# A change to a kernel

A Trainium2 kernel in raw Bass. Each change is traced through the code before it is run; then its result is given, and at the end why.

## The inputs

From the reference program:

~~~python
D_MODEL = 1024
BATCH = 1
SEQ = 512
DEPTH = 1
N_META = 16
EPS = 1e-6
D_FF = 2816
MLA_HEADS = 8
MLA_Q_RANK = 256
MLA_KV_RANK = 128
MLA_NOPE = 64
MLA_ROPE = 32
MLA_V = 64
ROPE_THETA = 10000.0
Q_BLOCK = 128
GDN_HEADS = 8
GDN_DK = 64
GDN_DV = 64
CONV_K = 4
CHUNK = 64
SPLITS = (MLA_Q_RANK, MLA_KV_RANK, MLA_ROPE,
          GDN_HEADS * GDN_DK, GDN_HEADS * GDN_DK, GDN_HEADS * GDN_DV,
          GDN_HEADS, GDN_HEADS, GDN_HEADS * GDN_DV,
          D_MODEL, D_MODEL)
D_IN = sum(SPLITS)
GDN_CONV_CH = 2 * GDN_HEADS * GDN_DK + GDN_HEADS * GDN_DV
HEAD_DIM = 64
D_MIX = D_MODEL
A_HEADS = D_MIX // 2 // HEAD_DIM
A_KV = A_HEADS // 4
B_HEADS = D_MIX // 2 // HEAD_DIM
B_KV = B_HEADS // 4
D_A = A_HEADS * HEAD_DIM
D_B = B_HEADS * HEAD_DIM
KV_A = A_KV * HEAD_DIM
KV_B = B_KV * HEAD_DIM
N_HEADS_TOTAL = A_HEADS + B_HEADS
SWA_WINDOW = 128
ATTN_BLOCK = 128
CMP_LEN = 32
CMP_STRIDE = 16
CMP_HIDDEN = 256
SEL_LEN = 64
SEL_TOPK = 16
NSA_WINDOW = 512
NSA_Q_CHUNK = 32
def setup_inputs(seed=0):
    out = dict(first_inputs(seed))
    for name, value in second_inputs(seed + 1).items():
        if name != "x":
            out[name + "_2"] = value
    return out
def setup_inputs(seed=0):
    import zlib
    import numpy as np
    out = dict(_drawn_inputs(seed))
    spreads = {}
    factors = {'ffn1_norm': 5.821,
     'mix_norm': 4.563,
     'q_norm': 8.0,
     'kv_norm': 8.0,
     'gdn_norm': 7.908,
     'ffn2_norm': 7.483,
     'final_norm': 2.902,
     'b_ada_2': 8.0,
     'norm_gain_2': 5.818,
     'b_nsa_gate_2': 8.0,
     'q_gain_a_2': 8.0,
     'k_gain_a_2': 8.0,
     'sinks_2': 49.783,
     'q_gain_b_2': 8.0,
     'k_gain_cmp_2': 8.0,
     'k_gain_sel_2': 8.0,
     'k_gain_win_2': 8.0,
     'cmp_pos_k_2': 8.0,
     'cmp_pos_v_2': 3.282,
     'w_cmp_k1_2': 5.766,
     'w_cmp_k2_2': 5.322,
     'rel_bias_2': 4.322}
    for name, (base, spread) in spreads.items():
        noise = np.random.default_rng([zlib.crc32(name.encode()), seed]).standard_normal(out[name].shape)
        drawn = base * np.exp(spread * noise) if base else spread * noise
        out[name] = __import__('jax').numpy.asarray(drawn.astype(out[name].dtype))
    for name, factor in factors.items():
        out[name] = (out[name] * factor).astype(out[name].dtype)
    return out
~~~

## The kernel

This version passes the check below. Parts that the changes do not touch are left out, as marked.

~~~python
import math
from contextlib import ExitStack
import numpy as np
import concourse.bass as bass
from concourse import mybir
P = 128
D_MODEL, SEQ, N_META, D_FF = 1024, 512, 16, 2816
EPS = 1e-6
KD = D_MODEL // P
T1 = N_META + SEQ
HT = T1 // 2
NH = 8
# ... lines 13 to 19 stand in the diff
PAD = NCH * CH - T1
NU = 4 * NCH
# ... lines 22 to 25 left out
NCMP = 31
NEG = -1.0e30
SLOT = 2048
# ... lines 29 to 35 left out
START = {}
_n = 0
for _name, _c, _ in STREAM:
    START[_name] = _n
# ... lines 40 to 61 left out
def build(nc, io):
# ... lines 63 to 70 left out
    def size(shape):
        n = 4
        for s in shape[1:]:
            n *= s
        return (n + 31) // 32 * 32
# ... lines 76 to 80 left out
    H = place("H", [P, KD, T1])
# ... lines 82 to 93 left out
    NSINK = place("NSINK", [P, NH])
    SNK = place("SNK", [P, 2 * NH])
    KEEP = place("KEEP", [P, T1])
    arena = top[0]
    SIZES = {}
    def region(start, *items):
        off, out = start, []
        for name, shape, dtype in items:
            out.append(at(name, shape, dtype, off))
            off += size(shape)
            assert off <= 229344, (name, off)
        return out + [off]
    U3 = [P, NU, CH]
    UH, UL, a_u = region(arena, ("UH", [P, KD, T1], f32r), ("UL", [P, KD, T1], f32r))
# ... lines 108 to 119 stand in the diff
        ("ADA", [P, 2, D_MODEL], f32), ("SILUC", [P, D_MODEL], f32), ("JUNK", [P, D_MODEL], f32),
        ("SILUT", [P, D_MODEL], f32))
    GHS, GLS, _ = region(a_u + size([P, T1]) + size([P, 48]), ("GHS", [P, FHALF, SEQ], f32r), ("GLS", [P, FHALF, SEQ], f32r))
    REV = TAB[0:16, TABS["oh"]:TABS["oh"] + 383]
    NROW = NCH * CH
    PR, CT, CTT, CHI, CLO, CF, a_w1 = region(
        a_u, ("PR", [P, 4, T1], f32), ("CT", [P, 2, T1], f32), ("CTT", [P, 2, T1], f32),
        ("CHI", [P, 3, T1], f32r), ("CLO", [P, 3, T1], f32r), ("CF", [P, 3, T1], f32))
    RQ, RK, _ = region(a_u + 8 * size([P, T1]) + size([P, 3, T1]), ("RQ", [P, T1], f32), ("RK", [P, T1], f32))
# ... lines 129 to 137 left out
    CHM, _ = region(a_qk, ("CHM", [P, 2, P], f32r))
# ... lines 139 to 142 left out
    GSQ, _ = region(a_tr - size([P, 8, T1]), ("GSQ", [P, 8, T1], f32))
    TR, a_prc = region(a_tr, ("TR", [40, 4, NROW], f32))
    EU, _ = region(a_tr, ("EU", U3, f32))
    PRC, GPB, _ = region(a_prc, ("PRC", [P, 12, NROW], f32), ("GPB", [P, NU], f32))
# ... lines 147 to 153 left out
    VTANH, _ = region(arena + 2 * size(U3), ("VTANH", [P, 4, T1], f32))
# ... lines 155 to 158 left out
    VN, _ = region(a_qk + 3 * size(U3), ("VN", [P, 2, 4, CH], f32))
    UL2, UH2, _ = region(a_prc + 12 * size([P, NROW]) - 2 * size([P, KD, SEQ]), ("UL2", [P, KD, SEQ], f32r),
                         ("UH2", [P, KD, SEQ], f32r))
    GOH, GOL, OSQ, OR, ZT, _ = region(
# ... lines 163 to 170 left out
    W1K, _ = region(a_v + 13 * size([P, SEQ]), ("W1K", [P, 16, 256], f32))
    W1V, _ = region(a_oc - size([P, QT, SEQ]) - size([P, 16, 256]), ("W1V", [P, 16, 256], f32))
    XP, _ = region(a_oc - size([P, QT, SEQ]), ("XP", [P, 2, 16, 64], f32))
    HTN, HCT, _ = region(a_oc, ("HTN", [P, 256], f32), ("HCT", [P, 256], f32))
    CPT, _ = region(a_oc, ("CPT", [NCMP, 2, NH, P], f32))
# ... lines 176 to 179 left out
    KSQ, KRS, BONR, PSH, PSL, _ = region(a_psq, ("KSQ", [P, 32], f32), ("KRS", [P, 32], f32), ("BONR", [P, P], f32r),
                                         ("PSH", [P, 2, SEQ], f32r), ("PSL", [P, 2, SEQ], f32r))
    PSQ, PRS = (TAB[:, TABS[x]:TABS[x] + 2 * SEQ].rearrange("p (a b) -> p a b", a=2) for x in ("cos", "lvl"))
    CPB, _ = region(a_v, ("CPB", [P, 4 * NH, NCMP], f32))
    YH, YL, _ = region(arena, ("YH", [P, KD, SEQ], f32r), ("YL", [P, KD, SEQ], f32r))
    PB2, PTS2, NM2, RS2, RI2, NMF, YW, _ = region(
# ... lines 186 to 188 left out
    OB, YF, _ = region(a_v, ("OB", [P, SEQ], f32), ("YF", [P, SEQ], f32))
    DSB = KEEP[:, 0:SEQ]
    RIX = PSQ[:, 0, :]
    PS = ctx.enter_context(nc.psum_tensor("PS", [P, 8, 512], f32))
# ... lines 193 to 197 left out
    IDENT, ONES, BONES = tab("ident"), tab("ones"), tab("bones")
# ... lines 199 to 236 left out
    mm_done, evac = sem("chunk_multiplied"), sem("chunk_evacuated")
    eps_rdy, dve_chain, act_chain = sem("constants_ready"), sem("vector_chain"), sem("scalar_chain")
    sq_rdy, ss_done, rstd_rdy = sem("squares_ready"), sem("square_sums_done"), sem("rstd_ready")
# ... lines 240 to 242 left out
    tanh_rdy, silu_rdy = sem("tanh_ready"), sem("silu_ready")
    gh_rdy, gl_rdy = sem("hidden_hi_ready"), sem("hidden_lo_ready")
# ... lines 245 to 267 left out
    st_rdy, ws_ps, vn_rdy, sa_ps, o_ps, o_ev = (sem(x) for x in (
# ... lines 269 to 290 left out
    sum_rdy, fsum, p_hi, p_lo, p_mm, snap, comb = (sem(x) for x in (
        "lower_weight_sums_ready", "whole_weight_sums_ready", "piece_hi_ready", "piece_lo_ready", "product_multiplied", "product_copied",
        "products_combined"))
    xn_rdy, fd_rdy, fs_rdy, f_hi, f_lo = (sem(x) for x in (
# ... lines 295 to 297 left out
    class Chain:
        def __init__(self, eng, s):
            self.eng, self.s, self.n, self.add = eng, s, 0, 0
        def __call__(self, ins):
            self.n += 1
            ins.then_inc(self.s, 1)
            self.eng.wait_ge(self.s, self.n + self.add)
# ... lines 305 to 308 left out
    def stream(eng, name, body, straight=False, first=0):
        n0, count = START[name], COUNT[name]
        at_ = ORDER.index(name)
        after = chunk_width(ORDER[at_ + 1], 0) if at_ + 1 < len(ORDER) else 0
        head = 2 if n0 == 0 else first
        def one(j):
            n = n0 + j
            body(n, j, n // 2, n % 2, chunk_width(name, (j + 1) % 2) if j + 1 < count else after)
        if straight:
            head = count
        for j in range(head):
            one(j)
        trips = (count - head - 1) // 2
        if trips > 1:
            with eng.Fori(0, trips) as i:
                for s in range(2):
                    n = n0 + head + s
                    body(2 * i + n, 2 * i + head + s, i + n // 2, n % 2,
                         chunk_width(name, (head + s + 1) % 2))
            done = head + 2 * trips
        else:
            done = head
        for j in range(done, count):
            one(j)
# ... lines 333 to 335 left out
    HS = SEQ // 2
# ... lines 337 to 339 left out
    def last_down(f, half, j):
        return f == 1 and half == 1 and isinstance(j, int) and j == KD - 1
    ROUND = {0: 0, 1: 1, 2: 2, 3: 3, 5: 4}
    NORMS = [(0, T1), (0, T1), (N_META, SEQ), (N_META, SEQ), (N_META, SEQ), (N_META, SEQ)]
    def factors(v):
        return KEEP if v in (0, 1, 2, 5) else RSTD
    def parts(v):
# ... lines 347 to 360 stand in the diff
    def seven(n):
        return isinstance(n, int) and n in SEVEN
    def ends_run(n):
        return n + 1 not in SEVEN
# ... lines 365 to 379 stand in the diff
        elif isinstance(n, int) and n - 2 in SEVEN:
# ... lines 381 to 388 stand in the diff
            t, n = divmod(b * UB + r, NCH)
# ... lines 390 to 399 left out
    def head_pairs():
        out = []
        for qi in range(QT):
            for b, kind in enumerate(("A", "sel", "win")):
                for j in range(4):
                    first = max(qi - 1, 0) if kind == "A" else 0
# ... lines 406 to 435 left out
    def _(sp):
        sp.dma_start(COL[:, :], io["cols"]).then_inc(col_ld, 16)
# ... lines 438 to 440 left out
        load_h(sp, 1)
        sp.dma_start(TAB[:, 0:TABS["cos"]], io["tabs"][:, 0:TABS["cos"]]).then_inc(ones_ld, 16)
        def load(name):
            def body(n, j, turn, slot, nxt):
                if isinstance(n, int) and n == 0:
                    return
                if isinstance(n, int) and n - 2 in SEVEN:
# ... lines 448 to 453 stand in the diff
                sp.dma_start(RAW[:, slot, 0:w], src).then_inc(raw_ld[slot], 16)
                if isinstance(n, int) and n == 1:
                    sp.dma_start(RELB[:, :], io["rel"]).then_inc(tab_ld, 16)
                    sp.dma_start(TAB[:, TABS["cos"]:], io["tabs"][:, TABS["cos"]:]).then_inc(tab_ld, 16)
            return body
        def spread_rows():
            sp.wait_ge(gt_d, 6)
            sp.dma_start(io["rows"][0], RW[B8, 0, :]).then_inc(row_st, 16)
            sp.dma_start(io["rows"][1], RW[A8, 1, :]).then_inc(row_st, 16)
            sp.wait_ge(row_st, 32)
            for i, (t, landed) in enumerate(((EU, kx_ld), (QX, qx_ld))):
                if i:
                    sp.wait_ge(kn_ps, 4)
# ... lines 467 to 479 left out
        for j in range(4):
            sp.wait_ge(evac, n0 + j + 1)
            sp.dma_start(io["out"][2 * j:2 * j + 2].rearrange("k p t -> p k t"),
                         H[:, 2 * j:2 * j + 2, N_META:T1]).then_inc(out_st, 16)
        sp.wait_ge(out_st, 64)
    @block.gpsimd
    def _(pool):
# ... lines 487 to 489 left out
        pool.wait_ge(xn_rdy, KD)
        G2(form(3), form(0), form(7), ALU.subtract).then_inc(fs_rdy, 1)
        pool.wait_ge(fd_rdy, 2)
        G2(form(6), form(2), form(1), ALU.subtract).then_inc(fs_rdy, 1)
# ... lines 494 to 509 left out
        for b in range(NB):
            G2(units(EU, b), units(EU, b), decay(b), ALU.subtract).then_inc(px_d, 1)
# ... lines 512 to 515 left out
        for b in range(NB):
            G2(units(IX, b), units(QX, b), decay(b), ALU.subtract).then_inc(px_d, 1)
# ... lines 518 to 529 left out
        for x, k in enumerate((3, 4, 5, 6, 7, 0, 1, 2)):
# ... lines 531 to 538 left out
            G1(gained, H[:, k, N_META:T1], col(GAIN[2], k), None, ALU.mult).then_inc(px_d, 1)
            pool.wait_ge(px_d, 39 + x)
            G2(UL2[:, k, :], gained, UH2[:, k, :].bitcast(f32), ALU.subtract).then_inc(ul_rdy, 1)
# ... lines 542 to 561 left out
        def gated(y, f, qi, ys):
# ... lines 563 to 565 left out
            G2(YL[:, f:f + 4, sl], tiles4(y[:, :]), YH[:, f:f + 4, sl].bitcast(f32), ALU.subtract).then_inc(ot_lo, 1)
# ... lines 567 to 579 left out
    def _(pe):
        mm = nc.tensor.matmul
        def mm3(out, slot, c, hi, lo, first, last, w=P):
            mm(out, WHI[:, slot, c:c + w], hi, start=first, stop=False)
            mm(out, WLO[:, slot, c:c + w], hi, start=False, stop=False)
            return mm(out, WHI[:, slot, c:c + w], lo, start=False, stop=last)
# ... lines 586 to 588 left out
        def square_sums(v):
            c0, w = NORMS[v]
            if v in SUMMED:
                turn, wide = SUMMED[v]
                pe.wait_ge(acc_rdy, sum(1 + KD // SUMMED[x][1] for x in (1, 3, 4)[:turn + 1]))
                for b, (a, n, c) in enumerate(pieces(w)):
                    for i in range(wide):
                        acc = TG[:, i, :] if wide == 2 else RSTD[:, c0 + a:c0 + a + n]
                        last = mm(PS[:, SUMS[v] + b, c:c + n], ONES, acc, start=i == 0, stop=i == wide - 1)
            else:
                pe.wait_ge(ones_ld, 16)
# ... lines 600 to 606 stand in the diff
            for _ in range(5):
                mm(PS[:, 7, 0:SEQ], KEEP[:, 0:P], KEEP[:, 0:SEQ], start=True, stop=True)
        def first_chunk(hi, lo):
            def products(k, which, stationary, moving, first, last_one):
                for b, (a, m, c) in enumerate(pieces(T1)):
                    out = mm(PS[:, 2 * which + b, c:c + m], stationary[:, 0, (which * KD + k) * P:(which * KD + k + 1) * P],
                             moving[:, k, a:a + m], start=first, stop=last_one)
# ... lines 614 to 627 left out
            last.then_inc(mm_done, 1)
# ... lines 629 to 633 left out
        def half_sums(half):
            pe.wait_ge(acc_rdy, SQUARED + half)
            if half:
# ... lines 637 to 643 stand in the diff
                for k in range(FHALF):
# ... lines 645 to 652 stand in the diff
        def seven_products(n):
            c, slot = SEVEN[n], n % 2
            pe.wait_ge(evac, n - 1)
            for i, (form, bank, starts, copies) in enumerate(PRODUCTS):
# ... lines 657 to 663 left out
                for k in range(KD // 2):
                    ks = slice(k * P, (k + 1) * P)
                    hi, lo = FH[:, form, k, 0:HT], FL[:, form, k, 0:HT]
                    ends = k == KD // 2 - 1
                    mm(out, whi[:, ks], hi, start=starts and k == 0, stop=False, skip_group_check=True)
                    mm(out, wlo[:, ks], hi, start=False, stop=False, skip_group_check=True)
                    last = mm(out, whi[:, ks], lo, start=False, stop=ends, skip_group_check=True)
# ... lines 671 to 677 stand in the diff
                        warm_up()
                        first_chunk(hi, lo)
                        return
                    if seven(n):
                        seven_products(n)
                        if ends_run(n):
                            pe.sem_inc(mm_done, n + 1 - SEVEN_FIRST[n])
# ... lines 685 to 690 left out
                    for k in range(KD):
# ... lines 692 to 694 left out
                        for which in range(2):
                            for b, (a, m, c) in enumerate(pieces(w)):
                                last = mm3(PS[:, 4 * slot + 2 * which + b, c:c + m], slot,
                                           (which * KD + k) * P, hi[:, k, a:a + m], lo[:, k, a:a + m],
                                           k == 0, k == KD - 1)
                    last.then_inc(mm_done, 1)
                def down(n, j, turn, slot, nxt):
# ... lines 702 to 714 stand in the diff
                stream(pe, f"f{f + 1}u{half}", up, straight=f == 0, first=2)
                if f == 0 and half == 0:
                    relative_rows()
                stream(pe, f"f{f + 1}d{half}", down, first=0 if f else 2)
# ... lines 719 to 728 left out
        def project(v, inside=None):
            c0, w = NORMS[v]
            hi, lo = parts(v)
            def body(n, j, turn, slot, nxt):
# ... lines 733 to 749 left out
                last.then_inc(mm_done, 1)
# ... lines 751 to 800 left out
        pe.sem_inc(mm_done, 1)
# ... lines 802 to 1138 left out
        for half in range(2):
# ... lines 1140 to 1259 left out
        last.then_inc(mm_done, 1)
# ... lines 1261 to 1264 left out
        def last_product(n, j, turn, slot, nxt):
# ... lines 1266 to 1273 left out
            last.then_inc(mm_done, 1)
        stream(pe, "wo2", last_product)
    @block.scalar
    def _(act):
        A = nc.scalar.activation
        chain = Chain(act, act_chain)
        def hi_part(n, slot, turn, w):
# ... lines 1281 to 1283 left out
            elif w:
                act.wait_ge(raw_ld[slot], 16 * turn + 16)
                place_free(act, n)
                A(WHI[:, slot, 0:w], RAW[:, slot, 0:w], ACT.Copy).then_inc(hi_rdy, 1)
        def piece_high(n, i):
            if i in (1, 4):
                act.wait_ge(sum_rdy, 2 * SEVEN[n] + (1 if i == 1 else 2))
            elif i in (2, 5):
                act.wait_ge(fsum, 2 * SEVEN[n] + (1 if i == 2 else 2))
# ... lines 1293 to 1295 left out
            A(piece_place(WHI, n, i), piece_source(n, i), ACT.Copy).then_inc(p_hi, 1)
        def form_high(i):
            if i in (3, 6):
                act.wait_ge(fs_rdy, 1 if i == 3 else 2)
# ... lines 1300 to 1306 stand in the diff
        def rstd(out, sums, d, scale=1.0, eps=0):
            chain(A(out, sums, ACT.Ln, bias=CST[0:out.shape[0], eps:eps + 1], scale=scale / d))
# ... lines 1309 to 1330 left out
        def high(v, k):
            c0, w = NORMS[v]
            A(parts(v)[0][:, k, 0:w], H[:, k, c0:c0 + w], ACT.Identity, scale=col(GAIN[v], k))\
                .then_inc(uh_rdy, 1)
        def forked(n, to, product):
            act.wait_ge(p_mm, 7 * SEVEN[n] + product + 1)
            A(bank_half(n, to), bank_half(n, 0), ACT.Copy).then_inc(snap, 1)
        def copied(n):
# ... lines 1339 to 1348 stand in the diff
                piece_high(n, 4)
# ... lines 1350 to 1356 stand in the diff
                piece_high(n + 1, 0)
# ... lines 1358 to 1360 left out
            if last:
                act.sem_inc(hi_rdy, n + 1 - SEVEN_FIRST[n])
                hi_part(n + 1, (n + 1) % 2, (n + 1) // 2, nxt)
            else:
                piece_high(n + 1, 2)
# ... lines 1366 to 1372 stand in the diff
            act.wait_ge(evac, n - 1)
            A(SILU1[:, q % 2, :], joined(4 * s + 2), ACT.Silu).then_inc(tanh_rdy, 1)
            if last:
                hidden_high(n, q, j)
        def ffn(f, c0, w):
            TANH, SILU, GF = staging(f)
            for half in range(2):
                m0 = f * FJ + half * FHALF - START[f"f{f + 1}u{half}"]
                def up(n, j, turn, slot, nxt):
# ... lines 1382 to 1385 left out
                    if not isinstance(n, int) or n >= 2:
# ... lines 1387 to 1392 stand in the diff
                        act.wait_ge(c_ld, 16)
                        A(SILUT[:, :], SILUC[:, :], ACT.Tanh, scale=0.5).then_inc(ct_rdy, 1)
                    act.wait_ge(gn_rdy, q + 1)
                    if not isinstance(q, int) or q >= 2:
# ... lines 1397 to 1415 stand in the diff
        act.wait_ge(eps_rdy, 1)
        chain(A(CST[:, 3:4], EPS_AP, ACT.Copy))
# ... lines 1418 to 1421 left out
        A(first_half(WHI, 0), first_half(RAW, 0), ACT.Copy).then_inc(hi_rdy, 1)
# ... lines 1423 to 1425 left out
        A(first_half(WHI, 1), first_half(RAW, 1), ACT.Copy).then_inc(hi_rdy, 1)
        act.wait_ge(h_ld[1], 16)
        for k in range(4, KD):
# ... lines 1429 to 1435 stand in the diff
            for t in (2 * c - 4, 2 * c - 3):
                act.wait_ge(cv_c, t + 1)
# ... lines 1438 to 1440 left out
        def conv_squares(c):
            t = 2 * c - 4
            act.wait_ge(cv_s, t + 2)
            A(GSQ[:, t:t + 2, :], PRC[:, t:t + 2, PAD:], ACT.Square).then_inc(l_sq, 2)
        def latents(j):
# ... lines 1446 to 1456 left out
            if j in (1, 2):
                act.wait_ge(evac, START["w1"] + j)
                for k in ((0, 1) if j == 1 else (2,)):
                    A(CF[:, k, :], PR[:, k, :], ACT.Square).then_inc(c_sq, 1)
            if j == 5:
                act.wait_ge(c_f, 1)
                A(CHI[:, :, :], CF[:, :, :], ACT.Copy).then_inc(c_hi, 1)
# ... lines 1464 to 1476 left out
        for h in range(NH):
            A(KH[CH:96, h, :], KROT[CH:96, 0, :], ACT.Copy).then_inc(kr_rdy, 1)
# ... lines 1479 to 1485 left out
        def copy_key(i, t, b):
            act.wait_ge(kn_ps, i)
            for p in range(2):
                A(halves(KH[0:CH, 2 * t + p, :]), PS[CH * p:CH * (p + 1), b:b + 2, 0:HT], ACT.Copy).then_inc(k_act, 1)
# ... lines 1490 to 1719 left out
        def compressed_factors():
            act.wait_ge(cmp_v, 6)
            A(KSQ[:, 0:NCMP], KCF[:, 0:NCMP], ACT.Square).then_inc(cmp_a, 1)
# ... lines 1723 to 1727 left out
        def compressed_probs(qi):
# ... lines 1729 to 1731 left out
            A(CPT[:, qi % 2, :, :].rearrange("p (a h) q -> p a (h q)", a=2), PS[0:NCMP, 6:8, 0:512],
              ACT.Copy).then_inc(ct_ev, 1)
        def compressed_copy(qi):
            act.wait_ge(co_ps, qi + 1)
            A(OC[:, qi, :], PS[:, 2 + qi % 2, :], ACT.Copy, scale=0.5).then_inc(co_rdy, 1)
# ... lines 1737 to 1777 left out
    def _(dve):
        V = nc.vector
        chain = Chain(dve, dve_chain)
        TT, STT, TS = V.tensor_tensor, V.scalar_tensor_tensor, V.tensor_scalar
        def lo_part(n, slot, w):
# ... lines 1783 to 1786 left out
            elif w:
                dve.wait_ge(hi_rdy, n + 2)
                place_free(dve, n)
                TT(WLO[:, slot, 0:w], RAW[:, slot, 0:w], WHI[:, slot, 0:w].bitcast(f32),
                   ALU.subtract).then_inc(lo_rdy, 1)
        def piece_low(n, i):
            c = SEVEN[n]
            dve.wait_ge(p_hi, 7 * c + i + 1)
            piece_free(dve, n, i)
            TT(piece_place(WLO, n, i), piece_source(n, i), piece_place(WHI, n, i).bitcast(f32), ALU.subtract)\
                .then_inc(p_lo, 1)
            if i == 1:
                dve.wait_ge(sum_rdy, 2 * c + 2)
                dve.wait_ge(p_lo, 7 * c + 1)
                TT(piece_source(n, 0), SX[:, :], piece_source(n, 0), ALU.add).then_inc(fsum, 1)
            elif i == 3:
                dve.wait_ge(fsum, 2 * c + 1)
                dve.wait_ge(p_lo, 7 * c + 4)
                TT(piece_source(n, 3), piece_source(n, 0), piece_source(n, 3), ALU.add).then_inc(fsum, 1)
        def lower_sums(n):
            c = SEVEN[n]
            dve.wait_ge(raw_ld[n % 2], 16 * (n // 2) + 16)
            if c:
# ... lines 1810 to 1817 stand in the diff
        def next_lo(n, slot, nxt):
            lo_part(n + 1, 1 - slot, nxt)
        def normed_halves(k):
            out = XB[:, 0:8:7, k, 0:HT] if k < KD // 2 else XB[:, 1:6:4, k - KD // 2, 0:HT]
            STT(out, halves(H[:, k, :]), col("ffn1", k), halves(KEEP[:, :]), ALU.mult, ALU.mult).then_inc(xn_rdy, 1)
        def form(i):
            return XB[:, i, :, 0:HT]
        def form_differences(i):
            if i == 4:
                dve.wait_ge(xn_rdy, KD)
                TT(form(4), form(5), form(7), ALU.subtract).then_inc(fd_rdy, 1)
            else:
                dve.wait_ge(fd_rdy, 1)
                TT(form(2), form(4), form(0), ALU.add).then_inc(fd_rdy, 1)
        def form_low(i):
            dve.wait_ge(f_hi, FORM_HI.index(i) + 1)
            if i in (0, 1, 2):
                dve.wait_ge(fs_rdy, 2 if i else 1)
            out, hi = FL[:, i, :, 0:HT], FH[:, i, :, 0:HT].bitcast(f32)
            if i == 2:
                last = STT(out, form(i), -1.0, hi, ALU.mult, ALU.subtract)
            else:
                last = TT(out, form(i), hi, ALU.subtract)
# ... lines 1841 to 1847 stand in the diff
                piece_low(n, 4)
                piece_low(n, 5)
# ... lines 1850 to 1855 stand in the diff
            else:
                lower_sums(n + 1)
                for i in range(5):
                    piece_low(n + 1, i)
            dve.wait_ge(p_mm, 7 * c + 6)
            dve.wait_ge(snap, 4 * c + 2)
            right, both = bank_half(n, 3), bank_half(n, 1)
            TT(right, SNAP[:, 0, :], right, ALU.add).then_inc(comb, 1)
# ... lines 1864 to 1870 stand in the diff
            dve.wait_ge(comb, 2 * c + 2)
            dve.wait_ge(gl_rdy, q - 1)
            STT(GF1[:, q % 2, :], joined(4 * s), -2.0, SILU1[:, q % 2, :], ALU.mult, ALU.mult).then_inc(evac, 1)
            if last:
                dve.wait_ge(evac, n + 1)
# ... lines 1876 to 1882 stand in the diff
            dve.wait_ge(uh_rdy, KD * ROUND[v] + k + 1)
            hi, lo = parts(v)
            STT(lo[:, k, 0:w], H[:, k, c0:c0 + w], col(GAIN[v], k), hi[:, k, 0:w].bitcast(f32), ALU.mult,
                ALU.subtract).then_inc(ul_rdy, 1)
        def start_sum(v, acc):
            V.memset(acc, 0.0).then_inc(acc_rdy, 1)
        def add_squares(v, j, h, tmp, acc):
# ... lines 1890 to 1896 left out
            if v == 4:
                STT(acc, tmp, MOD[:, 8 + j:9 + j], acc, ALU.mult, ALU.add).then_inc(acc_rdy, 1)
                TT(GF[:, 0, 0:SEQ], GF[:, 0, 0:SEQ], tmp, ALU.add).then_inc(s4_rdy, 1)
            else:
                TT(acc, acc, tmp, ALU.add).then_inc(acc_rdy, 1)
        def half_update(half, n):
# ... lines 1903 to 1907 left out
            else:
                dve.wait_ge(mm_done, n + 1)
# ... lines 1910 to 1921 left out
        def ada(m, slot, turn):
            dve.wait_ge(ada_ld[slot], 16 * turn + 16)
            if not isinstance(m, int) or m >= 1:
                dve.wait_ge(ada_used, m)
# ... lines 1926 to 1941 stand in the diff
                return
            if isinstance(q, int) and q == FJ + 1:
# ... lines 1944 to 1948 left out
        def modulation_factors():
# ... lines 1950 to 1954 left out
            chain(TS(MOD[:, 8:16], MOD[:, 8:16], EPS, None, ALU.add))
# ... lines 1956 to 1962 stand in the diff
                m0 = f * FJ + half * FHALF - n0
                def up(n, j, turn, slot, nxt):
# ... lines 1965 to 1968 left out
                    if not isinstance(n, int) or n >= 2:
# ... lines 1970 to 1975 stand in the diff
                    dve.wait_ge(rstd_rdy, TURN[3 * f])
                    if not isinstance(q, int) or q >= 2:
                        dve.wait_ge(gf_rdy, q - 1)
                    RSTD = factors(3 * f)
                    TT(SILU[:, slot, 0:w], psum(4 * slot, w), RSTD[:, c0:c0 + w], ALU.mult).then_inc(gn_rdy, 1)
                    dve.wait_ge(tanh_rdy, q + 1)
                    STT(SILU[:, slot, 0:w], TANH[:, slot, 0:w], 1.0, SILU[:, slot, 0:w], ALU.add, ALU.mult)\
                        .then_inc(silu_rdy, 1)
                    dve.wait_ge(silu_rdy, q + 1)
                    if not isinstance(q, int) or q >= 2:
                        dve.wait_ge(gl_rdy, q - 1)
                    TT(GF[:, slot, 0:w], SILU[:, slot, 0:w], psum(4 * slot + 2, w),
                       ALU.mult).then_inc(evac, 1)
# ... lines 1989 to 1995 stand in the diff
                    if half == 1 and j == 0:
# ... lines 1997 to 1999 left out
                        start_sum((1, 4)[f], RSTD[:, c0:c0 + w])
                        if f == 1:
                            dve.wait_ge(gl_rdy, 2 * FJ)
                            V.memset(GF[:, 0, 0:SEQ], 0.0).then_inc(s4_rdy, 1)
# ... lines 2004 to 2017 stand in the diff
                        if f == 0:
                            low(1, j)
                stream(dve, f"f{f + 1}u{half}", up, straight=f == 0, first=0 if half else 2)
# ... lines 2021 to 2027 stand in the diff
        V.memset(CST[:, 0:1], EPS).then_inc(eps_rdy, 1)
        V.memset(KEEP[:, 0:SEQ], 0.0).then_inc(eps_rdy, 1)
        dve.wait_ge(col_ld, 16)
        for i in range(2):
# ... lines 2032 to 2034 left out
            TT(first_half(WLO, i), first_half(RAW, i), first_half(WHI, i).bitcast(f32), ALU.subtract).then_inc(lo_rdy, 1)
            for k in range(4 * i, 4 * i + 4 - (1 - i)):
# ... lines 2037 to 2045 stand in the diff
                next_lo(n, slot, nxt)
                if inside:
                    inside(j)
                dve.wait_ge(mm_done, n + 1)
# ... lines 2050 to 2118 left out
        def gate_exponents():
# ... lines 2120 to 2122 left out
            TT(TR[R8, 2, :], RW[R8, 2, :], TR[R8, 1, :], ALU.subtract).then_inc(dve_chain, 1)
# ... lines 2124 to 2305 left out
        def pair_attention():
# ... lines 2307 to 2310 left out
            for i in range(n + 6):
                if i < n:
# ... lines 2313 to 2320 left out
                    for p in range(2):
                        for e, y in enumerate(x["pairs"]):
# ... lines 2323 to 2325 left out
                            first = NSINK[:, h:h + 1] if x["kind"] == "A" else NMF[:, p, fars - 1:fars] if w > near else 3.0e38
# ... lines 2327 to 2762 left out
def lay_out(x):
# ... lines 2764 to 2769 left out
        for half in range(2):
# ... lines 2771 to 2782 left out
    mg = np.zeros((16, P, SLOT), np.float32)
# ... lines 2784 to 2846 left out
~~~

## The check

Each version is built for the chip and then run in the instruction-level simulator with its race detector on. The run must end, and the outputs must be finite and agree with the reference within bounds. A version can fail by a data race, a semaphore race, a deadlock, NaN or inf, wrong values, a read of memory that it has not written, or a refusal by the build. The simulator fills memory that was never written with NaN and refuses most reads of bytes that still belong to an earlier tile.

## Change 1, to the kernel above

~~~diff
--- before.py
+++ after.py
@@ -13,7 +13,8 @@
 FJ = D_FF // P
 FHALF = FJ // 2
 PIECE = 4 * P
-FP = 272
+FP = 264
+PLAIN = 5
 QT = SEQ // P
 CH = 64
 NCH = (T1 + 48) // CH
@@ -108,12 +109,16 @@
     UHS, ULS, a_v = region(arena, ("UHS", [P, KD, SEQ], f32r), ("ULS", [P, KD, SEQ], f32r))
     a_v += 1024
     RSTD, SQ, _ = region(a_u, ("RSTD", [P, T1], f32), ("SQ", [P, KD, T1], f32))
-    FH, FL, SNAP, SX, TANH1, SILU1, GF1, GH, GL, _ = region(
-        arena, ("FH", [P, 7, 4, FP], f32r), ("FL", [P, 7, 4, FP], f32r), ("SNAP", [P, 1, HT], f32),
-        ("SX", [P, PIECE], f32), ("TANH1", [P, 2, T1], f32), ("SILU1", [P, 2, T1], f32), ("GF1", [P, 2, T1], f32),
-        ("GH", [P, FHALF, T1], f32r), ("GL", [P, FHALF, T1], f32r))
-    XB, _ = region(arena + size([P, 7, 4, FP]), ("XB", [P, 8, 4, FP], f32))
-    UH0, UL0, _ = region(arena, ("UH0", [P, KD, T1], f32r), ("UL0", [P, KD, T1], f32r))
+    SQ0, _ = region(arena, ("SQ0", [P, KD, T1], f32))
+    FL, FH, a_tanh = region(arena, ("FL", [P, 7, 4, FP], f32r), ("FH", [P, 7, 4, FP], f32r))
+    TANH1, SILU1, GF1, GHA, GLA, a_late = region(
+        a_tanh, ("TANH1", [P, 2, T1], f32), ("SILU1", [P, 2, T1], f32), ("GF1", [P, 2, T1], f32),
+        ("GHA", [P, PLAIN, T1], f32r), ("GLA", [P, PLAIN, T1], f32r))
+    GHB, GLB, _ = region(a_late, ("GHB", [P, FHALF - PLAIN, T1], f32r), ("GLB", [P, FHALF - PLAIN, T1], f32r))
+    UH0, UL0, _ = region(a_late, ("UH0", [P, KD, T1], f32r), ("UL0", [P, KD, T1], f32r))
+    XB, _ = region(arena, ("XB", [P, 8, 4, FP], f32))
+    SNAP, _ = region(a_tanh, ("SNAP", [P, 1, HT], f32))
+    SX, _ = region(a_tanh + size([P, T1]), ("SX", [P, PIECE], f32))
     _, _, _, TANH, SILU, GF, ADA, SILUC, JUNK, SILUT, _ = region(
         a_u, ("RSTD_", [P, T1], f32), ("GPAD", [P, 48], f32), ("ROOM", [P, 2 * FJ // 2, T1], f32),
         ("TANH", [P, 2, T1], f32), ("SILU", [P, 2, T1], f32), ("GF", [P, 2, T1], f32),
@@ -347,14 +352,16 @@
         return (UH0, UL0) if v == 0 else (UH2, UL2) if v == 2 else (UHS, ULS) if v >= 3 else (UH, UL)
     def staging(f):
         return (TANH, SILU, GF) if f else (TANH1, SILU1, GF1)
-    SEVEN_RUNS = (range(START["f1u1"], START["f1u1"] + FHALF),)
+    SEVEN_RUNS = (range(START["f1u0"] + PLAIN, START["f1u0"] + FHALF), range(START["f1u1"], START["f1u1"] + FHALF))
     SEVEN = {n: c for c, n in enumerate(n for run in SEVEN_RUNS for n in run)}
     SEVEN_FIRST = {n: run[0] for run in SEVEN_RUNS for n in run}
     RING = (4, 5, 6, 7, 3, 0, 1, 2)
     PIECES = (("raw", 0), ("sum", 0), ("raw", 0), ("raw", 1), ("raw", 2), ("raw", 1), ("raw", 3))
     PRODUCTS = ((0, 0, True, 0), (3, 1, True, 0), (2, 0, False, 1), (1, 2, False, 0), (4, 0, False, 3),
                 (5, 3, False, 0), (6, 0, False, 4))
-    FORM_HI = (0, 1, 5, 2, 3, 4, 6)
+    FORM_HI = (1, 5, 4, 0, 3, 2, 6)
+    HIGHS_IN = {1: (1, 5), 2: (4, 0, 3), 3: (2, 6)}
+    LOWS_IN = {2: (5, 4), 3: (1, 0, 3, 2), 4: (6,)}
     def bank_half(n, bank):
         c = 0 if bank % 2 else 512 - HT
         return PS[:, 4 * (n % 2) + bank, c:c + HT]
@@ -365,15 +372,19 @@
     def piece_source(n, i):
         kind, at_ = PIECES[i]
         return RAW[:, n % 2, at_ * PIECE:(at_ + 1) * PIECE] if kind == "raw" else SX[:, :]
+    def late_pieces(n):
+        return ends_run(n) and n < START["f1u1"]
+    def piece_back(n, i):
+        return 5 if late_pieces(n) and i >= 5 else 8
     def piece_place(t, n, i):
-        where = RING[(7 * (n - SEVEN_FIRST[n]) + i) % 8]
+        where = RING[(7 * (n - SEVEN_FIRST[n]) + i - piece_back(n, i)) % 8]
         return t[:, where // 4, where % 4 * PIECE:(where % 4 + 1) * PIECE]
     def piece_free(eng, n, i):
         q = 7 * (n - SEVEN_FIRST[n]) + i
         if q < 8:
             eng.wait_ge(mm_done, SEVEN_FIRST[n] - (1 if q < 4 else 0))
         else:
-            eng.wait_ge(p_mm, 7 * SEVEN[SEVEN_FIRST[n]] + q - 7)
+            eng.wait_ge(p_mm, 7 * SEVEN[SEVEN_FIRST[n]] + q - piece_back(n, i) + 1)
     def place_free(eng, n):
         if isinstance(n, int) and n - 1 in SEVEN:
             eng.wait_ge(p_mm, 7 * SEVEN[n - 1] + 2)
@@ -381,8 +392,10 @@
             eng.wait_ge(p_mm, 7 * SEVEN[n - 2] + 7)
         elif not isinstance(n, int) or n >= 2:
             eng.wait_ge(mm_done, n - 1)
-    def hidden(f):
-        return (GHS, GLS) if f else (GH, GL)
+    def hidden(f, part, j):
+        if f:
+            return (GHS, GLS)[part][:, j, :]
+        return ((GHA, GLA)[part][:, j, :] if j < PLAIN else (GHB, GLB)[part][:, j - PLAIN, :])
     def runs(b):
         out, r = [], 0
         while r < UB:
@@ -448,6 +461,8 @@
                     sp.wait_ge(p_lo, 7 * SEVEN[n - 2] + 7)
                 elif not isinstance(n, int) or n >= 2:
                     sp.wait_ge(lo_rdy, n)
+                if isinstance(n, int) and n == START["mg"]:
+                    sp.wait_ge(st_rdy, 2)
                 w = chunk_width(name, (n - START[name]) % 2 if isinstance(n, int) else
                                 (slot - START[name]) % 2)
                 src = io[name][j] if name != "mg" else io["mg"][j, :, 0:w]
@@ -600,7 +615,7 @@
                 pe.wait_ge(sq_rdy, KD + 1)
                 for b in range(4):
                     c = b % 2 * HT
-                    last = mm(PS[:, b, c:c + T1 // 4], ONES, SQ[:, 0, b * T1 // 4:(b + 1) * T1 // 4], start=True, stop=True)
+                    last = mm(PS[:, b, c:c + T1 // 4], ONES, SQ0[:, 0, b * T1 // 4:(b + 1) * T1 // 4], start=True, stop=True)
             last.then_inc(ss_done, 1)
         def warm_up():
             pe.wait_ge(eps_rdy, 2)
@@ -637,7 +652,7 @@
                 pe.wait_ge(rstd_rdy, TURN[4])
             mm(PS[:, SUMS[4], HS * half:HS * (half + 1)], ONES, RSTD[:, token_half(half)], start=True,
                stop=True).then_inc(ss_done, 1)
-        def down_by_halves(n, slot, gh, gl):
+        def down_by_halves(n, slot):
             for half in range(2):
                 if half:
                     pe.wait_ge(evac, n)
@@ -645,8 +660,8 @@
                     if half == 0:
                         pe.wait_ge(gl_rdy, 3 * FHALF + k + 1)
                     a = HS * half
-                    last = mm3(PS[:, 1 - half, 0:HS], slot, k * P, gh[:, k, a:a + HS], gl[:, k, a:a + HS],
-                               k == 0, k == FHALF - 1)
+                    last = mm3(PS[:, 1 - half, 0:HS], slot, k * P, hidden(1, 0, k)[:, a:a + HS],
+                               hidden(1, 1, k)[:, a:a + HS], k == 0, k == FHALF - 1)
                     if half and k == 7:
                         half_sums(0)
                 last.then_inc((half_ps, mm_done)[half], 1)
@@ -671,7 +686,6 @@
                 last.then_inc(p_mm, 1)
         def ffn(f, c0, w):
             hi, lo = parts(3 * f)
-            gh, gl = hidden(f)
             for half in range(2):
                 def up(n, j, turn, slot, nxt):
                     if isinstance(n, int) and n == 0:
@@ -702,13 +716,13 @@
                     pe.wait_ge(lo_rdy, n + 2)
                     pe.wait_ge(evac, n - 1)
                     if last_down(f, half, j):
-                        down_by_halves(n, slot, gh, gl)
+                        down_by_halves(n, slot)
                         return
                     for k in range(FHALF):
                         pe.wait_ge(gl_rdy, (2 * f + half) * FHALF + k + 1)
                         for b, (a, m, c) in enumerate(pieces(w)):
-                            last = mm3(PS[:, 4 * slot + b, c:c + m], slot, k * P, gh[:, k, a:a + m],
-                                       gl[:, k, a:a + m], k == 0, k == FHALF - 1)
+                            last = mm3(PS[:, 4 * slot + b, c:c + m], slot, k * P, hidden(f, 0, k)[:, a:a + m],
+                                       hidden(f, 1, k)[:, a:a + m], k == 0, k == FHALF - 1)
                     last.then_inc(mm_done, 1)
                 if f == 0 and half == 1:
                     pe.wait_ge(rev_rdy, 1)
@@ -1300,7 +1314,10 @@
             elif i in (2, 4):
                 act.wait_ge(fd_rdy, 2 if i == 2 else 1)
             else:
-                act.wait_ge(xn_rdy, 4 if i == 0 else KD)
+                act.wait_ge(xn_rdy, KD)
+            if i == 0:
+                act.wait_ge(fs_rdy, 1)
+                act.wait_ge(fd_rdy, 1)
             A(FH[:, i, :, 0:HT], XB[:, i, :, 0:HT], ACT.Copy, scale=-1.0 if i == 2 else 1.0).then_inc(f_hi, 1)
         def next_hi(n, turn, slot, nxt):
             hi_part(n + 1, 1 - slot, turn + slot, nxt)
@@ -1339,10 +1356,12 @@
             c = SEVEN[n]
             act.wait_ge(p_mm, 7 * c + 2)
             act.wait_ge(comb, 2 * c)
+            if c == 0:
+                act.wait_ge(silu_rdy, n)
             A(SNAP[:, 0, :], bank_half(n, 1), ACT.Copy).then_inc(snap, 1)
         def hidden_high(n, q, j):
             act.wait_ge(evac, n + 1)
-            A(GH[:, j, :], GF1[:, q % 2, :], ACT.Copy).then_inc(gh_rdy, 1)
+            A(hidden(0, 0, j), GF1[:, q % 2, :], ACT.Copy).then_inc(gh_rdy, 1)
         def seven_up(n, j, q, nxt):
             c, s, first, last = SEVEN[n], n % 2, n == SEVEN_FIRST[n], ends_run(n)
             if first:
@@ -1350,7 +1369,7 @@
             else:
                 hidden_high(n - 1, q - 1, j - 1)
             forked(n, 2, 0)
-            if first:
+            if first or late_pieces(n):
                 piece_high(n, 5)
                 piece_high(n, 6)
             if not last:
@@ -1366,7 +1385,7 @@
                 piece_high(n + 1, 3)
                 piece_high(n + 1, 4)
             forked(n, 1, 4)
-            if not last:
+            if not last and not late_pieces(n + 1):
                 piece_high(n + 1, 5)
                 piece_high(n + 1, 6)
             act.wait_ge(comb, 2 * c + 1)
@@ -1387,6 +1406,8 @@
                         next_hi(n, turn, slot, nxt)
                     elif n == 0:
                         hi_part(2, 0, 1, SLOT)
+                    for i in HIGHS_IN.get(n, ()) if isinstance(n, int) else ():
+                        form_high(i)
                     if isinstance(n, int) and n == START[f"f{f + 1}u0"]:
                         row_factors(3 * f)
                     if isinstance(n, int) and n == START["f2u0"]:
@@ -1397,19 +1418,16 @@
                         act.wait_ge(silu_rdy, q - 1)
                     A(TANH[:, slot, 0:w], SILU[:, slot, 0:w], ACT.Tanh, scale=0.5).then_inc(tanh_rdy, 1)
                     act.wait_ge(gf_rdy, q + 1)
-                    A(hidden(f)[0][:, j, 0:w], GF[:, slot, 0:w], ACT.Copy).then_inc(gh_rdy, 1)
+                    A(hidden(f, 0, j)[:, 0:w], GF[:, slot, 0:w], ACT.Copy).then_inc(gh_rdy, 1)
                 def down(n, j, turn, slot, nxt):
                     next_hi(n, turn, slot, nxt)
-                    if f == 0 and half == 0:
-                        for i in {2: FORM_HI[:3], 3: FORM_HI[3:5], 4: FORM_HI[5:]}.get(j, ()):
-                            form_high(i)
                     if half == 1 and j == 0:
                         logs_and_exps()
                     if f == 0 and half == 1:
                         act.wait_ge(evac, n + 1)
                         high(1, j)
                 stream(act, f"f{f + 1}u{half}", up, straight=f == 0, first=2)
-                stream(act, f"f{f + 1}d{half}", down, straight=f == 0 or half == 1)
+                stream(act, f"f{f + 1}d{half}", down, straight=half == 1, first=0 if f else 2)
         def only_weights(n, j, turn, slot, nxt):
             next_hi(n, turn, slot, nxt)
         load_h(act, 0)
@@ -1429,7 +1447,7 @@
             high(0, k)
         hi_part(1, 1, 0, SLOT)
         for k in range(KD):
-            A(SQ[:, k, :], H[:, k, :], ACT.Square).then_inc(sq_rdy, 1)
+            A(SQ0[:, k, :], H[:, k, :], ACT.Square).then_inc(sq_rdy, 1)
         logs_and_exps()
         ffn(0, 0, T1)
         def conv_tanh(c):
@@ -1810,8 +1828,7 @@
                 dve.wait_ge(p_lo, 7 * (c - 1) + 2)
                 dve.wait_ge(fsum, 2 * (c - 1) + 1)
             else:
-                dve.wait_ge(fs_rdy, 1)
-                dve.wait_ge(fd_rdy, 1)
+                dve.wait_ge(silu_rdy, n - 1)
             TT(SX[:, :], piece_source(n, 4), piece_source(n, 6), ALU.add).then_inc(sum_rdy, 1)
             dve.wait_ge(sum_rdy, 2 * c + 1)
             TT(piece_source(n, 4), piece_source(n, 0), piece_source(n, 4), ALU.add).then_inc(sum_rdy, 1)
@@ -1841,7 +1858,7 @@
             last.then_inc(f_lo, 1)
         def hidden_low(q, j):
             dve.wait_ge(gh_rdy, q + 1)
-            TT(GL[:, j, :], GF1[:, q % 2, :], GH[:, j, :].bitcast(f32), ALU.subtract).then_inc(gl_rdy, 1)
+            TT(hidden(0, 1, j), GF1[:, q % 2, :], hidden(0, 0, j).bitcast(f32), ALU.subtract).then_inc(gl_rdy, 1)
         def seven_up(n, j, q, nxt):
             c, s, first, last = SEVEN[n], n % 2, n == SEVEN_FIRST[n], ends_run(n)
             if first:
@@ -1850,6 +1867,9 @@
                 piece_low(n, 6)
             else:
                 hidden_low(q - 1, j - 1)
+            if late_pieces(n):
+                piece_low(n, 5)
+                piece_low(n, 6)
             if last:
                 dve.sem_inc(lo_rdy, n + 1 - SEVEN_FIRST[n])
                 lo_part(n + 1, (n + 1) % 2, nxt)
@@ -1864,7 +1884,7 @@
             dve.wait_ge(snap, 4 * c + 4)
             dve.wait_ge(comb, 2 * c + 1)
             TT(both, SNAP[:, 0, :], both, ALU.add).then_inc(comb, 1)
-            if not last:
+            if not last and not late_pieces(n + 1):
                 piece_low(n + 1, 5)
             dve.wait_ge(tanh_rdy, q + 1)
             dve.wait_ge(p_mm, 7 * c + 7)
@@ -1876,7 +1896,7 @@
                 for counted in (gn_rdy, silu_rdy, gf_rdy):
                     dve.sem_inc(counted, n + 1 - SEVEN_FIRST[n])
                 hidden_low(q, j)
-            else:
+            elif not late_pieces(n + 1):
                 piece_low(n + 1, 6)
         def low(v, k):
             c0, w = NORMS[v]
@@ -1926,16 +1946,14 @@
             STT(JUNK[:, :], ADA[:, slot, :], 0.5, SILUC[:, :], ALU.mult, ALU.mult,
                 accum_out=MOD[:, bass.ds(m, 1)] if not isinstance(m, int) else MOD[:, m:m + 1])\
                 .then_inc(ada_used, 1)
-        def normed_inputs(j):
-            if j == 0:
-                dve.wait_ge(mm_done, FHALF)
-            for k in range(4 * j, 4 * j + 4) if j < 2 else ():
-                normed_halves(k)
-        def forms(j):
-            if j == 2:
+        def forms(n):
+            if n == 1:
+                for k in range(KD):
+                    normed_halves(k)
+            if n == 2:
                 form_differences(4)
                 form_differences(2)
-            for i in range(2 * j - 6, min(2 * j - 4, 7)) if 3 <= j < 7 else ():
+            for i in LOWS_IN.get(n, ()):
                 form_low(i)
         def modulation(q, slot, turn, m0):
             if isinstance(q, int) and q == FJ:
@@ -1956,7 +1974,6 @@
             chain(TS(col("qa", 0, 2), col("qa", 0, 2), -0.125, None, ALU.mult))
             chain(TS(col("kc"), col("kc"), -1.0, None, ALU.mult))
         def ffn(f, c0, w):
-            gh, gl = hidden(f)
             TANH, SILU, GF = staging(f)
             for half in range(2):
                 n0 = START[f"f{f + 1}u{half}"]
@@ -1970,6 +1987,8 @@
                         next_lo(n, slot, nxt)
                     elif n == 0:
                         lo_part(2, 0, SLOT)
+                    if f == 0:
+                        forms(n)
                     if f == 1:
                         modulation(q, slot, turn, m0 - FJ)
                     dve.wait_ge(mm_done, n + 1)
@@ -1989,7 +2008,7 @@
                     dve.wait_ge(evac, n + 1)
                     TT(GF[:, slot, 0:w], GF[:, slot, 0:w], RSTD[:, c0:c0 + w], ALU.mult).then_inc(gf_rdy, 1)
                     dve.wait_ge(gh_rdy, q + 1)
-                    TT(gl[:, j, 0:w], GF[:, slot, 0:w], gh[:, j, 0:w].bitcast(f32),
+                    TT(hidden(f, 1, j)[:, 0:w], GF[:, slot, 0:w], hidden(f, 0, j)[:, 0:w].bitcast(f32),
                        ALU.subtract).then_inc(gl_rdy, 1)
                 def down(n, j, turn, slot, nxt):
                     next_lo(n, slot, nxt)
@@ -2004,14 +2023,10 @@
                     if last_down(f, half, j):
                         half_update(0, n)
                         return
-                    if f == 0 and half == 0:
-                        normed_inputs(j)
                     dve.wait_ge(mm_done, n + 1)
                     h = H[:, j, c0:c0 + w]
                     STT(h, psum(4 * slot, w), 0.25, h, ALU.mult, ALU.add)\
                         .then_inc(evac, 1)
-                    if f == 0 and half == 0:
-                        forms(j)
                     if half == 1:
                         dve.wait_ge(evac, n + 1)
                         add_squares((1, 4)[f], j, h, SILU[:, 0, 0:w], RSTD[:, c0:c0 + w])
@@ -2021,7 +2036,7 @@
                 if f == 0 and half == 0:
                     dve.wait_ge(rev_ps, 1)
                     TS(REV, PS[0:16, 7, 0:383], -1.0, None, ALU.mult).then_inc(rev_rdy, 1)
-                stream(dve, f"f{f + 1}d{half}", down, straight=f == 0 or half == 1)
+                stream(dve, f"f{f + 1}d{half}", down, straight=half == 1, first=0 if f else 2)
         V.memset(CST[:, 1:2], EPS * EPS)
         V.memset(CST[:, 4:5], 256 * EPS)
         V.memset(CST[:, 5:6], 4 * EPS)
@@ -2037,9 +2052,9 @@
                 low(0, k)
         lo_part(1, 1, SLOT)
         dve.wait_ge(sq_rdy, KD)
-        chain(TT(SQ[:, 0:4, :], SQ[:, 0:4, :], SQ[:, 4:8, :], ALU.add))
-        chain(TT(SQ[:, 0:2, :], SQ[:, 0:2, :], SQ[:, 2:4, :], ALU.add))
-        TT(SQ[:, 0, :], SQ[:, 0, :], SQ[:, 1, :], ALU.add).then_inc(sq_rdy, 1)
+        chain(TT(SQ0[:, 0:4, :], SQ0[:, 0:4, :], SQ0[:, 4:8, :], ALU.add))
+        chain(TT(SQ0[:, 0:2, :], SQ0[:, 0:2, :], SQ0[:, 2:4, :], ALU.add))
+        TT(SQ0[:, 0, :], SQ0[:, 0, :], SQ0[:, 1, :], ALU.add).then_inc(sq_rdy, 1)
         ffn(0, 0, T1)
         def project(dst, w, per, v=None, inside=None):
             def body(n, j, turn, slot, nxt):
~~~

### Trace

1. The diff, in order.
- `FP` 272 to 264, `PLAIN = 5`.
- Layout: `SQ0` at `arena`; `FL` before `FH`; hidden buffers split into `GHA/GLA` and `GHB/GLB`; `UH0/UL0` at `a_late`; `XB` over `FL`; `SNAP`, `SX` inside `TANH1`.
- `SEVEN_RUNS` gains chunks 5..10; `FORM_HI`, `HIGHS_IN`, `LOWS_IN` set a new form order.
- `piece_back` and `late_pieces` move pieces 5 and 6 of chunk 10.
- `hidden(f, part, j)` replaces `hidden(f)`; SP waits `st_rdy` 2 before `mg`; the square sums use `SQ0`.
- `form_high(0)` waits `fs_rdy` and `fd_rdy`; `copied` waits `silu_rdy`; `lower_sums` at c=0 waits `silu_rdy`.
- Forms move from f1d0 to chunks 1..4; f1d0 becomes a loop on ACT and DVE.

2. Bytes. One form is 4*264*4 = 4224. `FL` is arena+0..29568, `FH` 29568..59136. `TANH1`, `SILU1`, `GF1` end at 71808, `GHA/GLA` at 92928 = `a_late`. `GHB/GLB` end at 118272, `UL0` at 126720. The old end was 123168. The absolute arena base is left out, and `region` asserts the limit. `XB` is 33792 bytes: form i lies exactly on `FL` form i, and form 7 on `FH` form 0. `SQ0` covers XB forms 0..3. With FP = HT no column is padding.

3. Does `normed_halves` overwrite `SQ0` while PE reads it? It runs in `forms(1)`. At chunk 0 DVE passed `dve.wait_ge(rstd_rdy, TURN[3 * f])`, whose factors come from the sums PE took out of `SQ0`. Since H is first changed in f1d0, the normed input is right as well.

4. Form aliases. `form_high(0)` writes over form 7. Its readers are `form(3)` on Pool (fs_rdy 1) and `form(4)` on DVE (fd_rdy 1); both are now waited for. Form 7 itself is never a product operand.
Low parts write in place. Low 5: reader `form(4)` is done, because `form_differences(2)` waits fd_rdy 1; the high part is f_hi 2. Low 1 waits fs_rdy 2, which Pool gives after fd_rdy 2, so lows 0, 3, 2 that follow are free of every difference. Low 6 needs f_hi 7, and form 6's writer gave fs_rdy 2.
Low 4 is the close one: `form_differences(2)` reads form 4, and low 4 waits only f_hi 3, which implies fd_rdy 1. Can low 4 overwrite form 4 under that read? Both are on DVE, with low 5 between them. The Trainium skill calls VectorE's queue strict FIFO and says the next op does not start until the pipe empties, though a next op that is not held starts earlier; its measured hazard is read-after-write, whereas this is a later write after an earlier read. The reads are likely consumed before the later write lands. The other doubt is the detector's view.

5. Order of the form counts. ACT gives f_hi in order 1,5 | 4,0,3 | 2,6, equal to `FORM_HI`, so `FORM_HI.index(i) + 1` fits. DVE chunk 2 needs f_hi 3 from ACT chunk 2, reached after DVE finished chunk 1. DVE chunk 3 needs f_hi 6 from ACT chunk 3, and ACT chunk 2 ends on DVE chunk 2's results. No cycle arises. PE's wait on `f_lo` lies in left-out lines, so whether it counts by form cannot be read.

6. Entry to chunk 5 (slot 1, c=0). Pieces q=0..3 take slot 1 and wait mm_done 4, so chunk 3 is done; q=4..7 take slot 0 and wait mm_done 5. SP loads chunk 5 after lo_rdy 5, meaning the low part of chunk 3. `SX` lies in TANH1 slot 1, last read by chunk 3; `silu_rdy` n-1 = 4 closes that. `SNAP` lies in slot 0, last read by chunk 4; `act.wait_ge(silu_rdy, n)` = 5 closes that.
`SILU1` slot 1 is free at evac 4, and `GF1` slot 1 at gl_rdy 4.

7. `UH0/UL0` share bytes with `GHB/GLB`. The last reader is PE's plain chunk 4. The first write of `GHB` is hidden 5, after `act.wait_ge(evac, n + 1)` = 6, while DVE had waited mm_done 5 for chunk 4. Ordered. ADA and SILUC bytes also lie there; their loads are left out, and the old GH/GL covered them too.

8. Middle and end of the run. Chunk 9 gives q=28..34, ring 4,5,6,7,0,1,2. Chunk 10 gives q=35..39, ring 3..7; late q=40,41 go to ring 3 and 4 (places 7 and 3) instead of 0 and 1. They wait p_mm 40-4 = 36 and 37, exactly the products that read pieces 35 and 36. Chunk 11 in slot 1 is 11*128 = 1408 columns, places 4..6, ring 0..2; those held q=32..34. `place_free` waits p_mm 37, so no collision.
Can the late pieces deadlock? ACT first does `forked(n, 2, 0)` at p_mm 36, then piece 5, then piece 6 at p_mm 37; products 0 and 1 need only pieces 0 and 1, made during chunk 9. DVE waits p_hi 41 and 42, then takes chunk 11. `fsum` 12 came in chunk 9. It moves.

9. Counters. hi_rdy and lo_rdy are 6 after chunk 4, plus 10+1-5 = 6 gives 12; chunk 11 makes 13 = n+2. gn, silu and gf counters go 5+6 = 11, then +11 = 22 as f=1 expects. mm_done goes 5+6 = 11. c continues at 6 for chunk 19, where `lower_sums` waits p_lo 37 and fsum 11, both final for chunk 10. SP's load of chunk 12 waits p_lo 42.

10. f1d0 as a loop: head 2, trips (8-2-1)//2 = 2, so n=13..16 symbolic, then 17 and 18. First symbolic turn: n=13, slot 1, turn 6; `hi_part(14, 0, 7)` waits 16*7+16 on raw_ld[0], right. Chunks 12 and 13, which need the special waits, have integer n in the head; chunk 19's pieces come from integer n=18. Removed `normed_inputs` and `forms(j)` calls took their waits along to chunk 1. `hidden(1, 0, j)[:, 0:w]` takes the symbolic j as an index as before; for f=0, `j < PLAIN` sees only integers.

11. f1d1 writes UH/UL over arena 0..33792 and RSTD over FH form 1. All run products precede them through evac 30.
`relative_rows` writes bank 7 after chunk 10; its wait on chunk 9's bank is left out.

12. SP's `st_rdy` 2 before `mg`. Would DVE block on mg's first chunk before making st_rdy 2? The order of streams and the place of the state code are left out; `elif w:` shows that a prefetch can be skipped. No printed line makes a cycle.

13. Weighing. The printed aliases, rings and counts agree. The riskiest new access is FH form 0 over XB form 7, closed by `act.wait_ge(fs_rdy, 1)` with `act.wait_ge(fd_rdy, 1)`. Open risks are low 4's same-engine overwrite and the unseen `f_lo` and `st_rdy` lines, a race first and a deadlock second. The forecast is a pass.

Verdict before the run: it passes the check (chance of passing: 70 in 100).

### Result

The version passed the check. It also gave the right result on a Trainium2 chip.

## Why change 1 passed

A near version read memory that it had not written, or went out of bounds:

~~~text
RuntimeError: Attempt to read data for sbuf tensor SQ_68 (id: 25) accessed memory that's potentially conflicting with
  - UHS_65 (line 71, 
~~~

From that version to this one:

~~~diff
--- before.py
+++ after.py
@@ -109,6 +109,6 @@
     UHS, ULS, a_v = region(arena, ("UHS", [P, KD, SEQ], f32r), ("ULS", [P, KD, SEQ], f32r))
     a_v += 1024
-    RSTD, _ = region(a_u, ("RSTD", [P, T1], f32))
-    SQ, _ = region(arena, ("SQ", [P, KD, T1], f32))
+    RSTD, SQ, _ = region(a_u, ("RSTD", [P, T1], f32), ("SQ", [P, KD, T1], f32))
+    SQ0, _ = region(arena, ("SQ0", [P, KD, T1], f32))
     FL, FH, a_tanh = region(arena, ("FL", [P, 7, 4, FP], f32r), ("FH", [P, 7, 4, FP], f32r))
     TANH1, SILU1, GF1, GHA, GLA, a_late = region(
@@ -616,5 +616,5 @@
                 for b in range(4):
                     c = b % 2 * HT
-                    last = mm(PS[:, b, c:c + T1 // 4], ONES, SQ[:, 0, b * T1 // 4:(b + 1) * T1 // 4], start=True, stop=True)
+                    last = mm(PS[:, b, c:c + T1 // 4], ONES, SQ0[:, 0, b * T1 // 4:(b + 1) * T1 // 4], start=True, stop=True)
             last.then_inc(ss_done, 1)
         def warm_up():
@@ -1448,5 +1448,5 @@
         hi_part(1, 1, 0, SLOT)
         for k in range(KD):
-            A(SQ[:, k, :], H[:, k, :], ACT.Square).then_inc(sq_rdy, 1)
+            A(SQ0[:, k, :], H[:, k, :], ACT.Square).then_inc(sq_rdy, 1)
         logs_and_exps()
         ffn(0, 0, T1)
@@ -2053,7 +2053,7 @@
         lo_part(1, 1, SLOT)
         dve.wait_ge(sq_rdy, KD)
-        chain(TT(SQ[:, 0:4, :], SQ[:, 0:4, :], SQ[:, 4:8, :], ALU.add))
-        chain(TT(SQ[:, 0:2, :], SQ[:, 0:2, :], SQ[:, 2:4, :], ALU.add))
-        TT(SQ[:, 0, :], SQ[:, 0, :], SQ[:, 1, :], ALU.add).then_inc(sq_rdy, 1)
+        chain(TT(SQ0[:, 0:4, :], SQ0[:, 0:4, :], SQ0[:, 4:8, :], ALU.add))
+        chain(TT(SQ0[:, 0:2, :], SQ0[:, 0:2, :], SQ0[:, 2:4, :], ALU.add))
+        TT(SQ0[:, 0, :], SQ0[:, 0, :], SQ0[:, 1, :], ALU.add).then_inc(sq_rdy, 1)
         ffn(0, 0, T1)
         def project(dst, w, per, v=None, inside=None):
~~~

The place that could most easily have broken is the moved square buffer. The first norm now stages squares at `arena`, on bytes that `XB` takes later. The change does this under a new name, `SQ0, _ = region(arena, ("SQ0", [P, KD, T1], f32))`, and leaves `SQ` declared behind `RSTD` at `a_u`.

The near version moved `SQ` itself to `arena`. `UHS` also begins there: 8*512*4 = 16384 bytes against 8*528*4 = 16896 for `SQ`, so `UHS` lies wholly inside it. Its message, cut short here, names these two: a read of `SQ` that potentially conflicts with `UHS`. The reader is likely a later user of `SQ` in lines left out, since `parts` gives `UHS` only for `v >= 3` and the printed uses belong to the first norm. With both names kept, `SQ` spans arena+35904 to 52800, clear of `UHS`. The rule comes from the message and the check: in the simulator, most reads of bytes must be made under the tensor that owns them.

Inside the change, `FH` form 0 lies on `XB` form 7; `act.wait_ge(fs_rdy, 1)` and `act.wait_ge(fd_rdy, 1)` hold `form_high(0)` until both readers of form 7 are done.

The trace in hindsight. The forecast was right. Step 4 decided the aliases well, but step 3 tested only `SQ0`; no step asked who else uses `SQ`, the near version's fault.

Step 10 is false: "Chunks 12 and 13, which need the special waits". With chunk 10 the last of the run, they are 11 (`n - 1 in SEVEN`) and 12 (`n - 2 in SEVEN`); 13 needs none and opens the loop. Its sentence that the removed calls "took their waits along to chunk 1" is false too: `dve.wait_ge(mm_done, FHALF)` is deleted, not moved. It had kept `XB` off `UH0/UL0` while PE read them, and `XB` no longer shares their bytes.

Step 9 is false: "both final for chunk 10". p_lo 37 and fsum 11 are intermediate; chunk 10 ends at 42 and 12.

The result settles, for the checker, step 4's doubt on low 4 and the unseen `f_lo`, bank 7 and `st_rdy` lines of steps 5, 11 and 12, which rested on left-out code. The chip run gave right values.

To carry over. When a scratch tensor is moved to bytes that another tensor uses later, list every user of its name across the whole kernel; if later users remain, check whether the old name still stands at its old place.
